# A change to a kernel

A Trainium2 kernel in Tile for eight cores. Each change is traced through the code before it is run; then its result is given, and at the end why.

## The inputs

From the reference program:

~~~python
D_MODEL = 1024
BATCH = 1
SEQ = 256
DEPTH = 2
GRID_W = 64
CTX_LEN = 256
EPS = 1e-6
N_MOD = 9
MIX_W = D_MODEL
POOL_W = MIX_W // 4
GLA_W = MIX_W // 4
ATT_W = MIX_W // 4
FNET_W = MIX_W - POOL_W - GLA_W - ATT_W
POOL_WINDOWS = (2, 4, 8, 16)
POOL_GW = POOL_W // len(POOL_WINDOWS)
GLA_HEADS = 4
GLA_DV = GLA_W // GLA_HEADS
GLA_DK = GLA_DV // 2
GLA_RANK = 16
GLA_TAU = 16.0
GLA_CHUNK = 64
ATT_HD = 64
ATT_QH = ATT_W // ATT_HD
ATT_KVH = 2
ATT_GROUP = ATT_QH // ATT_KVH
ROPE_FREQS = ATT_HD // 4
ROPE_THETA = 10000.0
Q_BLOCK = 128
FNET_HEADS = 4
FNET_HD = FNET_W // FNET_HEADS
D_FF = 2816
PROJ_SIZES = (POOL_W,
              GLA_HEADS * GLA_DK, GLA_HEADS * GLA_DK, GLA_W, GLA_RANK, GLA_RANK, GLA_W,
              ATT_QH * ATT_HD, ATT_KVH * ATT_HD, ATT_KVH * ATT_HD,
              FNET_W)
D_IN = sum(PROJ_SIZES)
kernel_name = 'hybrid_parallel_group_diffusion_block'
_drawn_inputs = setup_float32
def setup_float32(seed: int = 0) -> dict:
    key = jax.random.key(0)
    ks = jax.random.split(key, 24)
    f32 = jnp.float32
    L, D = DEPTH, D_MODEL
    def nrm(k, shape, s):
        return jax.random.normal(k, shape, f32) * s
    return {
        'x': nrm(ks[0], (BATCH, SEQ, D), 1.0),
        'c': nrm(ks[1], (BATCH, D), 1.0),
        'ctx': nrm(ks[2], (BATCH, CTX_LEN, D), 1.0),
        'c_ctx': nrm(ks[3], (D,), 1.0),
        'w_mod': nrm(ks[4], (L, D, N_MOD * D), 0.5 * D ** -0.5),
        'b_mod': nrm(ks[5], (L, N_MOD * D), 0.01),
        'norm_g': 1.0 + nrm(ks[6], (L, 3, D), 0.02),
        'ffn_wg': nrm(ks[7], (L, 2, D, D_FF), D ** -0.5),
        'ffn_wu': nrm(ks[8], (L, 2, D, D_FF), D ** -0.5),
        'ffn_wd': nrm(ks[9], (L, 2, D_FF, D), D_FF ** -0.5),
        'w_in': nrm(ks[10], (L, D, D_IN), D ** -0.5),
        'w_out': nrm(ks[11], (L, MIX_W, D), MIX_W ** -0.5),
        'pool_w': nrm(ks[12], (L, len(POOL_WINDOWS), POOL_GW, POOL_GW), POOL_GW ** -0.5),
        'pool_scale': 1.0 + nrm(ks[13], (L, POOL_W), 0.1),
        'gla_wa': nrm(ks[14], (L, 2, GLA_RANK, GLA_HEADS * GLA_DK), GLA_RANK ** -0.5),
        'gla_ba': nrm(ks[15], (L, 2, GLA_HEADS * GLA_DK), 0.1),
        'gla_norm': 1.0 + nrm(ks[16], (L, GLA_DV), 0.02),
        'att_qnorm': 1.0 + nrm(ks[17], (L, ATT_HD), 0.02),
        'att_knorm': 1.0 + nrm(ks[18], (L, ATT_HD), 0.02),
        'fnet_w': nrm(ks[19], (L, FNET_W, FNET_W), FNET_W ** -0.5),
        'final_norm': 1.0 + nrm(ks[20], (D,), 0.02),
    }
def setup_float32(seed=0):
    import zlib
    import numpy as np
    out = dict(_drawn_inputs(seed))
    spreads = {}
    factors = {'b_mod': 4.073,
     'norm_g': 5.725,
     'pool_scale': 2.929,
     'gla_ba': 8.0,
     'gla_norm': 8.0,
     'att_qnorm': 8.0,
     'att_knorm': 8.0,
     'final_norm': 2.955}
    for name, (base, spread) in spreads.items():
        noise = np.random.default_rng([zlib.crc32(name.encode()), seed]).standard_normal(out[name].shape)
        drawn = base * np.exp(spread * noise) if base else spread * noise
        out[name] = __import__('jax').numpy.asarray(drawn.astype(out[name].dtype))
    for name, factor in factors.items():
        out[name] = (out[name] * factor).astype(out[name].dtype)
    return out
def setup_inputs():
    return {k: jnp.asarray(v).astype(jnp.bfloat16) for k, v in setup_float32(0).items()}
~~~

## The kernel

This version passes the check below. Parts that the changes do not touch are left out, as marked.

~~~python
import heapq
import ml_dtypes
import numpy as np
from concourse import bass, mybir
from concourse.kernels.custom_comms.mesh import tile_mesh_einops_device
BF = mybir.dt.bfloat16
HF = mybir.dt.float16
HS = 64.0
F32 = mybir.dt.float32
I32 = mybir.dt.int32
ACT = mybir.ActivationFunctionType
ALU = mybir.AluOpType
AX = mybir.AxisListType
GROUPS = [list(range(8))]
EPS = 1e-6
EPS_HI = float(np.float32(EPS).astype(ml_dtypes.bfloat16))
EPS_LO = EPS - EPS_HI
ALLC = ("core_a", "core_b", "hbm")
FT = [(0, 128), (128, 128), (256, 96)]
STREAMS = ("C", "L")
def input_shard_spec():
    return {
        "x": (None, ALLC, None),
        "ctx": (None, ALLC, None),
        "ffn_wg": (None, None, None, ALLC),
        "ffn_wu": (None, None, None, ALLC),
        "ffn_wd": (None, None, ALLC, None),
    }
# ... lines 29 to 80 left out
    half = np.zeros((2, 128, 2))
# ... lines 82 to 98 left out
def kernel(tc, ins, outs, dbg=None):
    nc = tc.nc
    pid = nc.sync.partition_id()
    head, half = pid // 2, pid % 2
    consts = {k: nc.inline_tensor(v, name="cst_" + k) for k, v in _constants().items()}
    const32 = nc.inline_tensor(_constants32(), name="cst_f32")
    with tc.sbuf_pool(name="cst", bufs=1) as cp, \
# ... lines 106 to 108 left out
        def const(shape, dt, name):
            return cp.tile(shape, dt, name=name)
        def bank(dt=F32, cols=512, parts=128):
            return pp.tile([parts, cols], dt, name="bank", tag="bank", bufs=8)
        def wtile(shape, name, bufs=2, dt=BF):
            return wp.tile(shape, dt, name=name, tag=name, bufs=bufs)
        def act(shape, dt, name, bufs=1):
            return ap.tile(shape, dt, name=name, tag=name, bufs=bufs)
        def dump(name, ap_):
            if dbg is not None:
                dbg(nc, name, ap_)
        stage = const([72, 128], BF, "stage")
        nc.scalar.dma_start(out=stage[0:8, :], in_=ins["c"][0].rearrange("(a b) -> a b", b=128))
        nc.scalar.dma_start(out=stage[8:16, :], in_=ins["c_ctx"][:].rearrange("(a b) -> a b", b=128))
        identb = const([128, 128], BF, "identb")
        nc.scalar.dma_start(out=identb[:], in_=consts["ident"][:])
        xrows = const([64, 1024], BF, "xrows")
        nc.scalar.dma_start(out=xrows[0:32, :], in_=ins["ctx"][0])
        nc.scalar.dma_start(out=xrows[32:64, :], in_=ins["x"][0])
        identh = const([128, 128], HF, "identh")
        nc.gpsimd.tensor_copy(identh[:], identb[:])
        wmods = []
        for l, lo, n in ((0, 0, 3), (0, 3072, 6), (1, 0, 3), (1, 3072, 6)):
            wmods.append([l, lo, n, None])
        def wm_tile(k):
            l, lo, n, _ = wmods[k]
            wmods[k][3] = cp.tile([128, 8, n * 128], BF, name=f"wmod{k}", tag=f"wmod{k % 2}", bufs=1)
            return wmods[k][3]
        def wm_src(k):
            l, lo, n, _ = wmods[k]
            return ins["w_mod"][l, :, bass.ds(pid * (n * 128) + lo, n * 128)].rearrange("(c p) n -> p c n", p=128)
        nc.sync.dma_start(out=wm_tile(0)[:], in_=wm_src(0))
        nc.sync.dma_start(out=stage[16:64, :], in_=ins["norm_g"][:].rearrange("l j (a b) -> (l j a) b", b=128))
        bst = const([72, 2, 128], BF, "bst")
        nc.sync.dma_start(out=bst[:], in_=ins["b_mod"][:].rearrange("l (a b) -> a l b", b=128))
        nc.sync.dma_start(out=stage[64:72, :], in_=ins["final_norm"][:].rearrange("(a b) -> a b", b=128))
        last_pe, held = [None], [None]
        def mm(*args, **kw):
            last_pe[0] = nc.tensor.matmul(*args, **kw)
            return last_pe[0]
        def ld(out, in_):
            i = nc.sync.dma_start(out=out, in_=in_)
            if held[0] is not None:
                tc.add_manual_dep(i.ins, held[0].ins.name,
                                  mybir.DependencyInfo(mybir.DependencyClass.Sync, mybir.DependencyReason.DATA), reason="pace")
        def load_wmod(k):
            t, src = wm_tile(k), wm_src(k)
            n = 2 if wmods[k][2] == 3 else 4
            for h in range(n):
                w = 8 // n
                ld(out=t[:, w * h:w * h + w, :], in_=src[:, w * h:w * h + w, :])
                yield
# ... lines 161 to 176 left out
        for _ in range(2):
# ... lines 178 to 185 left out
        def load_mix(l):
# ... lines 187 to 192 left out
            small = wtile([128, 1], "small")
            nc.vector.memset(small[:], 1.0)
            ld(out=small[0:32, 0:1], in_=ins["gla_norm"][l, bass.ds(half * 32, 32)].unsqueeze(1))
            ld(out=small[64:96, 0:1], in_=ins["pool_scale"][l, bass.ds(pid * 32, 32)].unsqueeze(1))
            bd = wtile([128, 96], "bd")
            nc.vector.memset(bd[:], 0.0)
            ld(out=bd[0:64, 0:32], in_=ins["pool_w"][l].rearrange("h c d -> (h c) d")[bass.ds(head * 64, 64), bass.ds(half * 32, 32)])
            ld(out=bd[64:128, 32:96], in_=consts["cds"][:].rearrange("q a b -> (q a) b")[bass.ds(half * 64, 64), :])
            gq = wtile([128, 2, 64], "gq")
            ld(out=gq[:, 0, :], in_=ins["att_qnorm"][l].partition_broadcast(128))
            ld(out=gq[:, 1, :], in_=ins["att_knorm"][l].partition_broadcast(128))
            m = mixw[l] = dict(wa=wa, smallb=small, bd=bd, gq=gq)
            yield
            w_in = ins["w_in"][l]
            wc = wtile([128, 8, 320], "wc")
            wt = wtile([128, 8, 256], "wt")
            m.update(wc=wc, wt=wt)
            def cols(dst, lo, n):
                ld(out=dst, in_=w_in[:, bass.ds(lo, n) if not isinstance(lo, int) else slice(lo, lo + n)]
                                  .rearrange("(c p) n -> p c n", p=128))
            cols(wc[:, :, 0:32], 768, 32)
            cols(wc[:, :, 32:64], pid * 32 + 800, 32)
            yield
            cols(wc[:, :, 64:96], head * 32 + 256, 32)
            cols(wc[:, :, 128:160], head * 32 + 384, 32)
            yield
            cols(wt[:, :, 0:64], head * 64 + 1056, 64)
            cols(wt[:, :, 64:128], (head // 2) * 64 + 1312, 64)
            yield
            cols(wt[:, :, 128:192], (head // 2) * 64 + 1440, 64)
            cols(wt[:, :, 192:224], pid * 32 + 512, 32)
            yield
            cols(wt[:, :, 224:256], head * 64 + (1 - half) * 32 + 512, 32)
            cols(wc[:, :, 192:256], head * 64, 64)
            yield
            cols(wc[:, :, 256:320], head * 64 + 1568, 64)
            yield
            wo = wtile([128, 1024], "wo")
            nc.gpsimd.memset(wo[32:64, :], 0.0)
            wo2 = wtile([64, 1024], "wo2")
            w_out = ins["w_out"][l]
            ld(out=wo[0:32, :], in_=w_out[bass.ds(pid * 32 + 256, 32), :])
            ld(out=wo[64:96, :], in_=w_out[bass.ds(pid * 32, 32), :])
            ld(out=wo2[:], in_=w_out[bass.ds(head * 64 + 512, 64), :])
            yield
            wof = wtile([128, 2, 1024], "wof", 1)
# ... lines 239 to 268 left out
        def prep_cols(l):
            wc = mixw[l]["wc"]
            nc.gpsimd.tensor_copy(wc[:, :, 96:128], wc[:, :, 64:96])
            nc.gpsimd.tensor_copy(wc[:, :, 160:192], wc[:, :, 128:160])
# ... lines 273 to 296 left out
        big_warm = const([128, 512], HF, "big_warm")
# ... lines 298 to 306 left out
        def first_transposes():
            px = bank(BF, 1024)
            for c in range(8):
                nc.tensor.transpose(px[:, 64 * c:64 * c + 64], xrows[:, 128 * c:128 * c + 128], identb[0:64, 0:64])
            for s, name in enumerate(STREAMS):
                x[name] = const([128, 8, 32], F32, "x" + name)
                nc.vector.tensor_copy(x[name][:], px[:, 0:512].rearrange("p (c t) -> p c t", c=8)[:, :, 32 * s:32 * s + 32])
            pn = bank(BF, 1024)
            nc.tensor.transpose(pn[:, 0:72], stage[:, :], identb[0:72, 0:72])
            nc.tensor.transpose(pn[:, 72:144], bst[:, 0, :], identb[0:72, 0:72])
            nc.tensor.transpose(pn[:, 144:216], bst[:, 1, :], identb[0:72, 0:72])
            nc.vector.tensor_copy(gains[:], pn[:, 0:216])
        def bmod(l):
            return gains[:, 72 + 72 * l:144 + 72 * l]
# ... lines 321 to 323 left out
        def compute_mod(k):
            l, lo, n, w = wmods[k]
            pm = bank()
            for b in range(n):
                for c in range(8):
                    mm(pm[:, 2 * b:2 * b + 2], w[:, c, 128 * b:128 * b + 128], sc[:, :, c],
                                     start=c == 0, stop=c == 7)
            mine = const([128, 2 * n], F32, f"modmine{k}")
            mine_copy[0] = nc.vector.tensor_copy(mine[:], pm[:, 0:2 * n])
            allm = const([128, 8, 2 * n], F32, f"modall{k}")
            tile_mesh_einops_device(tc, allm[:], mine[:], repeat="R p f -> S p R f", replica_groups=GROUPS, stream="M")
            wmods[k][3] = allm
        def finish_mod(k):
            l, lo, n, allm = wmods[k]
            b0 = lo // 128
            nc.vector.tensor_tensor(mod[l][:, b0:b0 + 8 * n, :], allm[:].rearrange("p r (b s) -> p (r b) s", s=2),
                                    bmod(l)[:, b0:b0 + 8 * n].unsqueeze(2).broadcast_to([128, 8 * n, 2]), op=ALU.add)
        def mods(l, j, s):
            if (l, j, s) not in modd:
                si = STREAMS.index(s)
                m = mod[l]
                a = const([128, 8], F32, f"A{l}{j}{s}")
                nc.vector.scalar_tensor_tensor(a[:], m[:, 24 * j + 8:24 * j + 16, si], 1.0,
                                               gains[:, 16 + 24 * l + 8 * j:24 + 24 * l + 8 * j], op0=ALU.add, op1=ALU.mult)
                sh = const([128, 8], F32, f"S{l}{j}{s}")
                nc.vector.tensor_copy(sh[:], m[:, 24 * j:24 * j + 8, si])
                g = const([128, 8], F32, f"G{l}{j}{s}")
                nc.vector.tensor_scalar(g[:], m[:, 24 * j + 16:24 * j + 24, si], 1.0 if j == 1 else 0.5 * HS, None, op0=ALU.mult)
                modd[l, j, s] = (a, sh, g)
            return modd[l, j, s]
        def all_mods(l, js):
            for j in js:
                for s in STREAMS:
                    mods(l, j, s)
        def bc_t(v8):
            return v8.unsqueeze(2).broadcast_to([128, 8, 32])
        def bc_c(v32):
            return v32.unsqueeze(1).broadcast_to([128, 8, 32])
# ... lines 362 to 397 left out
        def bc_t(v8):
            return v8.unsqueeze(2).broadcast_to([128, 8, 32])
        def bc_c(v32):
            return v32.unsqueeze(1).broadcast_to([128, 8, 32])
        full, got, hids = {}, {}, {}
        def gather(s, h):
            full[s] = act([128, 8, 8, 32], HF, "full" + s)
            tile_mesh_einops_device(tc, full[s][:], h[:], repeat="R p c t -> S p c R t", replica_groups=GROUPS, stream=s)
        def norm_gather(s, l, j, T, by_act):
            a, sh, _ = mods(l, j, s)
            xa = act([128, 8, 32], F32, "xa" + s)
            nc.vector.tensor_tensor(xa[:], x[s][:], bc_t(a[:]), op=ALU.mult)
            r = yield from norm_stats(s, T, by_act)
            nc.vector.tensor_tensor(xa[:], xa[:], bc_c(r[:]), op=ALU.mult)
            yield T + (1.8 if by_act else 2.85)
            h = act([128, 8, 32], HF, "h" + s)
            nc.vector.tensor_tensor(h[:], xa[:], bc_t(sh[:]), op=ALU.add)
            dump(f"h{l}{j}{s}", h)
            gather(s, h)
        def scatter(s, gate, mats, T):
            part = act([128, 8, 8, 32], HF, "part" + s)
            n, early = len(mats), 3
            pds = {}
            def products(oc, ks):
                if oc not in pds:
                    pds[oc] = bank()
                for k in ks:
                    lhs, rhs = mats[k]
                    mm(pds[oc][:, 0:256], lhs(oc), rhs, start=k == 0, stop=k == n - 1)
            for oc in range(early):
                products(oc, range(n - 1))
            yield T + 0.131 * (n - 1) * early
            for oc in range(8):
                products(oc, range(n - 1, n) if oc < early else range(n))
                yield T + 0.131 * ((n - 1) * max(early, oc + 1) + oc + 1)
                src = pds[oc][:, 0:256].rearrange("p (s t) -> p s t", s=8)
                if oc % 3:
                    nc.scalar.activation(part[:, oc, :, :], src, ACT.Copy, scale=gate[:, oc:oc + 1])
                else:
                    nc.vector.tensor_scalar(part[:, oc, :, :], src, gate[:, oc:oc + 1], None, op0=ALU.mult)
            got[s] = act([128, 8, 8, 32], HF, "got" + s)
            tile_mesh_einops_device(tc, got[s][:], part[:],
                                    rearrange="R p c S t -> S p R c t", replica_groups=GROUPS, stream=s)
        def reduce_add(s, T):
            ps = bank()
            for r in range(8):
                mm(ps[:, 0:256], identh[:], got[s][:, r, :, :].rearrange("p c t -> p (c t)"), start=r == 0, stop=r == 7)
            yield T + 1.1
            xs = x[s]
            nc.vector.tensor_tensor(xs[:].rearrange("p c t -> p (c t)"), xs[:].rearrange("p c t -> p (c t)"), ps[:, 0:256], op=ALU.add)
            yield T + 1.5
        def ffn(s, l, j, T):
            wg, wu, wd = ffnw[l, j]
            hid, h = act([128, 3, 256], HF, "hid" + s), full[s]
            for f, (lo, m) in enumerate(FT):
                pg = bank()
                for g, w in ((0, wg), (1, wu)):
                    for c in range(8):
                        mm(pg[0:m, 256 * g:256 * g + 256], w[:, c, lo:lo + m], flat(h, c), start=c == 0, stop=c == 7)
                    yield T + 2.3 * f + 1.15 * g + 1.15
                sg = act([128, 256], F32, "sg" + s)
                nc.scalar.activation(sg[0:m, :], pg[0:m, 0:256], ACT.Silu)
                nc.vector.scalar_tensor_tensor(hid[0:m, f, :], sg[0:m, :], 1.0 / HS, pg[0:m, 256:512], op0=ALU.mult, op1=ALU.mult)
            yield T + 7.1
            gate = mods(l, 0 if j == 0 else 2, s)[2]
            yield from scatter(s, gate, [(lambda oc, f=f, m=m: wd[0:m, f, 128 * oc:128 * oc + 128], hid[0:m, f, :])
                                         for f, (lo, m) in enumerate(FT)], T + 7.1)
            R = T + (12.0 if (s, l, j) == ("L", 1, 0) else 13.4)
            yield R
            yield from reduce_add(s, R)
            dump(f"x{l}{'ac'[j]}{s}", x[s])
        def flat(h, c):
            return h[:, c, :, :].rearrange("p r t -> p (r t)")
        kt_keep, vv_keep = {}, {}
        big = {}
        for k, shp, dt in (("cn", [128, 2, 256], BF), ("sn", [128, 2, 256], BF), ("pool", [128, 2, 256], BF), ("mask", [128, 768], BF),
                           ("dec", [128, 12 * 128 + 4], HF), ("sel", [128, 256], HF), ("half", [128, 2], F32)):
            big[k] = const(shp, dt, "big_" + k)
        def load_big():
            ld(out=big["dec"][:], in_=consts["dec"][:])
            yield
            ld(out=big["mask"][:], in_=consts["mask"][:])
            ld(out=big["sel"][:], in_=consts["sel"][bass.ds(half * 128, 128), :])
            ld(out=big["half"][:], in_=consts["half"][bass.ds(half * 128, 128), :])
            yield
            ld(out=big["cn"][:], in_=consts["cn"][:].rearrange("(t p) n -> p t n", p=128))
            ld(out=big["sn"][:], in_=consts["sn"][:].rearrange("(t p) n -> p t n", p=128))
            ld(out=big["pool"][:], in_=consts["pool"][:].rearrange("h a b -> (h a) b")[bass.ds(head * 256, 256), :]
                              .rearrange("(t p) n -> p t n", p=128))
            yield
        rTs = {s: const([65, 256], HF, "rT" + s) for s in STREAMS}
        for s in STREAMS:
            nc.vector.memset(rTs[s][64:65, :], 1.0)
        ys = {s: const([128, 256], HF, "y" + s) for s in STREAMS}
        for s in STREAMS:
            nc.vector.memset(ys[s][32:64, :], 0.0)
        kz = {s: const([128, 2, 2, 64], HF, "kz" + s) for s in STREAMS}
        for s in STREAMS:
            nc.vector.memset(kz[s][:], 0.0)
        vvs = {s: const([128, 2, 192], HF, "vv" + s) for s in STREAMS}
        for s in STREAMS:
            nc.vector.memset(vvs[s][:, :, 64:128], 1.0)
        state = const([64, 9, 64], F32, "state")
        nc.vector.memset(state[:, 0, :], 0.0)
        def mix(s, l, with_out, T):
            m = mixw[l]
            wc, wt, h = m["wc"], m["wt"], full[s]
            lat = s == "L"
            def cm(dst, lo, n):
                for c in range(8):
                    mm(dst, wc[:, c, lo:lo + n], flat(h, c), start=c == 0, stop=c == 7)
            def tm(t):
                for c in range(8):
                    mm(p4v[:, t, :], flat(h, c)[:, 128 * t:128 * t + 128], wt[:, c, :], start=c == 0, stop=c == 7)
            p3 = bank()
            cm(p3[0:64, 0:256], 0, 64)
            yield T + 0.9
            rT = rTs[s]
            nc.scalar.copy(rT[0:64, :], p3[0:64, 0:256])
            p4 = bank()
            p4v = p4[:].rearrange("p (t n) -> p t n", t=2)
            tm(0)
            yield T + 1.5
            pz = bank()
            for t in range(2):
                mm(pz[:, 64 * t:64 * t + 64], rT[:, 128 * t:128 * t + 128], m["wa"][:], start=True, stop=True)
            if with_out:
                eo = act([64, 256], F32, "eo" + s)[32:64, :]
                nc.gpsimd.tensor_scalar(eo, rT[32:64, :], 3e4, -43.0, op0=ALU.min, op1=ALU.max)
            yield T + 1.75
            ab = act([128, 128], F32, "ab" + s)
            nc.scalar.activation(ab[:], pz[:, 0:128], ACT.Abs)
            tm(1)
            yield T + 2.2
            nc.scalar.activation(ab[:], ab[:], ACT.Exp, scale=-1.0)
            yield T + 2.55
            nc.scalar.activation(ab[:], ab[:], ACT.Ln, bias=1.0)
            yield T + 2.7
            p2 = bank()
            cm(p2[:, 0:256], 64, 128)
            yield T + 2.9
            ls = act([128, 128], HF, "ls" + s)
            nc.vector.scalar_tensor_tensor(ls[:], pz[:, 0:128], 0.0, ab[:], op0=ALU.min, op1=ALU.subtract)
            sq = act([128, 2, 128], F32, "asq" + s)
            nc.scalar.activation(sq[:], p4v[:, :, 0:128], ACT.Square)
            yield T + 3.2
            vv = vvs[s]
            vv_keep[s] = vv
            nc.scalar.copy(vv[:].rearrange("p t (a d) -> p t a d", a=3)[:, :, 0:3:2, :],
                           p4v[:, :, 128:256].rearrange("p t (a d) -> p t a d", a=2))
            ss = act([128, 4], F32, "ass" + s)
            nc.vector.tensor_reduce(ss[:], sq[:].rearrange("p t (k d) -> p (t k) d", k=2), axis=AX.X, op=ALU.add)
            yield T + 3.5
            dmat = big["dec"][:, 0:1536].rearrange("p (g l i) -> p g l i", g=4, l=3)
            dtot = big["dec"][:, 1536:1540]
            pe0, pe1 = bank(), bank() if with_out else None
            for lv in range(3 if with_out else 1):
                for g in (2, 3, 0, 1) if with_out else (2, 3):
                    for t in range(2):
                        lt = ls[:, 64 * t + 32 * (g % 2):64 * t + 32 * (g % 2) + 32]
                        rows = slice(32 * g, 32 * g + 32)
                        dst = pe1[rows, 128 * t:128 * t + 128] if lv == 2 else pe0[rows, 256 * lv + 128 * t:256 * lv + 128 * t + 128]
                        mm(dst, lt, dmat[:, g, lv, :], start=True, stop=True, tile_position=(0, 32 * g))
                if lv == 0:
                    for dd in range(2):
                        for t in range(2):
                            tt = t if dd == 0 else 1 - t
                            mm(pz[32 * dd:32 * dd + 32, 256 + 2 * tt:258 + 2 * tt], ls[:, 64 * t + 32 * dd:64 * t + 32 * dd + 32],
                               dtot[:, 2 * dd:2 * dd + 2], start=True, stop=True, tile_position=(0, 32 * dd))
            qk = act([128, 256], HF, "qk" + s)
            nc.scalar.activation(qk[:], p2[:, 0:256], ACT.Copy, scale=vec[:, 0:1])
            yield T + 3.7
            nc.scalar.activation(ss[:], ss[:], ACT.Ln, bias=eps_ap, scale=1.0 / 64)
            yield T + 4.0
            nc.scalar.activation(ss[:], ss[:], ACT.Exp, scale=-0.5)
            yield T + 4.2
            if with_out:
# ... lines 575 to 577 left out
            lo = 0 if with_out else 64
            nc.scalar.activation(e0[lo:128, :], pe0[lo:128, 0:256], ACT.Exp)
            xr = act([128, 2, 2, 64], F32, "axr" + s)
            nc.vector.tensor_tensor(xr[:], p4v[:, :, 0:128].rearrange("p t (k d) -> p t k d", k=2),
                                    ss[:].rearrange("p (t k) -> p t k", t=2).unsqueeze(3).broadcast_to([128, 2, 2, 64]), op=ALU.mult)
            yield T + 4.5
            dec = act([64, 4], F32, "dec" + s)
            nc.scalar.activation(dec[:], pz[0:64, 256:260], ACT.Exp)
            kh = act([64, 256], HF, "kh" + s)
            nc.vector.tensor_tensor(kh[:], e0[64:128, :], qk[64:128, :], op=ALU.mult)
            if with_out:
                e2 = act([128, 256], F32, "e2" + s)
                nc.scalar.activation(e2[:], pe0[:, 256:512], ACT.Exp)
            yield T + 4.7
            qkn = act([128, 2, 2, 64], HF, "qkn" + s)
            xf = xr[:].rearrange("p t k d -> p (t k d)")
            if lat:
                t1 = act([128, 256], F32, "t1" + s)
                t2 = act([128, 256], F32, "t2" + s)
                nc.gpsimd.tensor_tensor(t1[:], xf, m["tcos"][:].rearrange("p t k d -> p (t k d)"), op=ALU.mult)
                half_of = lambda a, hb: a.rearrange("p (a b f) -> p a b f", b=2, f=16)[:, :, hb, :]
                sf = m["tsin"][:].rearrange("p t k d -> p (t k d)")
                for hb in range(2):
                    nc.vector.tensor_tensor(half_of(t2[:], hb), half_of(xf, 1 - hb), half_of(sf, hb), op=ALU.mult)
            yield T + 5.0
            pk = bank(HF, 1024)
            for t in range(2):
                nc.tensor.transpose(pk[:, 64 * t:64 * t + 64], kh[:, 128 * t:128 * t + 128], identh[0:64, 0:64])
            if with_out:
                e1 = act([128, 256], HF, "e1" + s)
                nc.scalar.activation(e1[:], pe1[:, 0:256], ACT.Exp)
            yield T + 5.1
            pkv = pk[:, 0:128].rearrange("p (t k) -> p t k", t=2)
            z = kz[s]
            for c in range(2):
                nc.vector.tensor_copy(z[64 * c:64 * c + 64, :, c, :], pkv[64 * c:64 * c + 64])
            yield T + 5.3
            if lat:
                nc.vector.tensor_tensor(qkn[:].rearrange("p t k d -> p (t k d)"), t1[:], t2[:], op=ALU.add)
            else:
                nc.vector.tensor_tensor(qkn[:].rearrange("p t k d -> p t (k d)"), xr[:].rearrange("p t k d -> p t (k d)"),
                                        m["gf"][:].rearrange("p k d -> p (k d)").unsqueeze(1).broadcast_to([128, 2, 128]), op=ALU.mult)
            if with_out:
                q0 = act([64, 256], HF, "q0" + s)
                nc.gpsimd.tensor_tensor(q0[:], e0[0:64, :], qk[0:64, :], op=ALU.mult)
            yield T + 5.5
            pkvm = bank()
            kvv = pkvm[0:64, 0:256].rearrange("p (c v) -> p c v", c=4)
            for dd in range(2):
                for c in range(4):
                    slot = c if dd == 0 else 3 - c
                    mm(kvv[32 * dd:32 * dd + 32, slot, :], z[:, c // 2, c % 2, 32 * dd:32 * dd + 32],
                       vv[:, c // 2, 128:192], start=True, stop=True, tile_position=(0, 32 * dd))
            if with_out:
                un = act([128, 256], HF, "un" + s)
                nc.scalar.copy(un[:], p1[:, 0:256])
            yield T + 5.8
            pq = bank()
            sel = big["sel"][:].rearrange("p (t i) -> p t i", t=2)
            if with_out:
                for t in range(2):
                    mm(pq[0:64, 256:384], qkn[:, t, 0, :], sel[:, t, :], start=t == 0, stop=t == 1)
            for t in range(2):
                mm(pq[0:64, 128 * t:128 * t + 128], qkn[:, t, 1, :], identh[:], start=True, stop=True)
            base = 0 if s == "C" else 4
            def state_step(c):
                nc.vector.scalar_tensor_tensor(state[:, base + c + 1, :], state[:, base + c, :], dec[:, c:c + 1], kvv[:, c, :],
                                               op0=ALU.mult, op1=ALU.add)
            state_step(0)
            yield T + 6.1
            qkT = act([64, 384], HF, "qkT" + s)
            nq = 384 if with_out else 256
            nc.scalar.copy(qkT[:, 0:nq], pq[0:64, 0:nq])
            kt_keep[s] = qkT
            if not with_out:
                for c in range(1, 4):
                    yield T + 6.1 + 0.33 * c
                    state_step(c)
                return
            qs = [act([64, 256], dt, f"qt{k}" + s) for k, dt in enumerate((BF, HF))]
            ks = [act([64, 256], dt, f"kt{k}" + s) for k, dt in enumerate((BF, HF))]
            nc.vector.scalar_tensor_tensor(qs[0][:], e2[0:64, :], 1e16, qk[0:64, :], op0=ALU.min, op1=ALU.mult)
            state_step(1)
            yield T + 6.3
            pg = bank()
            for t in range(2):
                mm(pg[:, 96 * t:96 * t + 96], un[:, 128 * t:128 * t + 128], m["bd"][:], start=True, stop=True)
            yield T + 6.5
            nc.vector.scalar_tensor_tensor(ks[0][:], e2[64:128, :], 1e16, qk[64:128, :], op0=ALU.min, op1=ALU.mult)
            state_step(2)
            gg = act([128, 2, 96], HF, "gg" + s)
            nc.scalar.copy(gg[:].rearrange("p t n -> p (t n)"), pg[:, 0:192])
            yield T + 6.6
            srcs = ["L", "C"] if lat else ["C"]
            nk = 256 * len(srcs)
            psc = bank()
            for i, so in enumerate(srcs):
                mm(psc[:, 256 * i:256 * i + 256], qkT[:, 256:384], kt_keep[so][:, 0:256], start=True, stop=True)
            nc.scalar.activation(eo, eo, ACT.Exp, scale=-1.0)
            yield T + 6.8
            nc.vector.tensor_tensor(qs[1][:], e1[0:64, :], qk[0:64, :], op=ALU.mult)
            state_step(3)
            nc.vector.tensor_tensor(ks[1][:], e1[64:128, :], qk[64:128, :], op=ALU.mult)
            yield T + 7.0
            nm = act([128, 1], F32, "nm" + s)
            nc.vector.tensor_reduce(nm[:], psc[:, 0:nk], axis=AX.X, op=ALU.max, negate=True)
            sb = act([64, 4, 64], HF, "sb" + s)
            nc.scalar.copy(sb[0:32, :, :], state[0:32, base:base + 4, :])
            nc.scalar.copy(sb[32:64, :, :], state[32:64, base:base + 4, :][:, ::-1, :])
            py = bank()
            for t in range(2):
                mm(py[64:96, 0:256], gg[:, t, 0:32], big["pool"][:, t, :], start=t == 0, stop=t == 1, tile_position=(0, 64))
            for t in range(2):
                mm(py[96:128, 0:256], gg[:, t, 32:64], big["cn"][:, t, :], start=t == 0, stop=False, tile_position=(0, 96))
                mm(py[96:128, 0:256], gg[:, t, 64:96], big["sn"][:, t, :], start=False, stop=t == 1, tile_position=(0, 96))
            half_q = lambda a, dd: a.rearrange("p (c h i) -> p c h i", h=2, i=32)[:, :, 1 - dd, :]
            pas = [bank(), bank()]
            for dd in range(2):
                dk = slice(32 * dd, 32 * dd + 32)
                for t in range(2):
                    cols = slice(128 * t, 128 * t + 128)
                    mm(pas[dd][:, cols], ks[0][dk, cols], qs[0][dk, cols], start=True, stop=True)
            for dd in range(2):
                dk = slice(32 * dd, 32 * dd + 32)
                for t in range(2):
                    cols = slice(128 * t, 128 * t + 128)
                    mm(pas[dd][:, 256 + 64 * t:320 + 64 * t], ks[1][dk, cols], half_q(qs[1][dk, cols], dd), start=True, stop=True)
            yield T + 7.5
            ams = []
            for dd in range(2):
                a = act([128, 384], HF, f"am{dd}" + s)
                nc.vector.tensor_tensor(a[:], pas[dd][:, 0:384], big["mask"][:, 384 * dd:384 * dd + 384], op=ALU.mult)
                ams.append(a)
            yield T + 7.7
            pr = act([128, 512], HF, "pr" + s)
            nc.scalar.activation(pr[:, 0:nk], psc[:, 0:nk], ACT.Exp, bias=nm[:])
            yield T + 7.9
            po = bank()
            for c in range(4):
                mm(po[0:64, 64 * c:64 * c + 64], sb[:, c, :], q0[:, 64 * c:64 * c + 64], start=c == 0, stop=False,
                   skip_group_check=True)
            for dd in range(2):
                for t in range(2):
                    dst = po[0:64, 128 * t:128 * t + 128]
                    mm(dst, vv[:, t, 128:192], ams[dd][:, 128 * t:128 * t + 128], start=False, stop=False, skip_group_check=True)
                    mm(half_q(dst, dd), vv[:, t, 128:192], ams[dd][:, 256 + 64 * t:320 + 64 * t], start=False, stop=t == 1 and dd == 1,
                       skip_group_check=True)
            y = ys[s]
            nc.vector.tensor_scalar(y[64:128, :], py[64:128, 0:256], m["small"][64:128, 0:1], None, op0=ALU.mult)
            yield T + 8.4
            ppt = bank(HF, 1024)
            for k in range(nk // 128):
                nc.tensor.transpose(ppt[:, 128 * k:128 * k + 128], pr[:, 128 * k:128 * k + 128], identh[:])
            nc.scalar.activation(eo, eo, ACT.Ln, bias=1.0)
            yield T + 8.7
            prT = act([128, 512], HF, "prT" + s)
            nc.scalar.copy(prT[:, 0:nk], ppt[:, 0:nk])
            yield T + 8.9
            osq = act([64, 256], BF, "osq" + s)
            nc.scalar.activation(osq[:], po[0:64, 0:256], ACT.Square)
            yield T + 9.2
            nc.scalar.activation(eo, eo, ACT.Exp, scale=-1.0)
            nc.gpsimd.tensor_tensor(eo, eo, rT[32:64, :], op=ALU.mult)
            pat = bank()
            for k in range(nk // 128):
                mm(pat[:, 0:128], vv_keep[srcs[k // 2]][:, k % 2, 0:128],
                   prT[:, 128 * k:128 * k + 128], start=k == 0, stop=k == nk // 128 - 1)
            yield T + 9.4
            pss = bank()
            mm(pss[0:32, 0:256], ones64[:], osq[:], start=True, stop=True)
            yield T + 9.7
            rs = act([32, 256], F32, "rs" + s)
            nc.scalar.activation(rs[:], pss[0:32, 0:256], ACT.Ln, bias=eps_ap[0:32])
            rec = act([128, 128], F32, "rec" + s)[64:128, :]
            nc.vector.reciprocal(rec, pat[64:128, 0:128])
            yield T + 10.0
            y2 = act([64, 2, 128], HF, "y2" + s)
            for q in range(2):
                nc.vector.scalar_tensor_tensor(y2[:, q, :], pat[0:64, 0:128], big["half"][0:64, q:q + 1], rec, op0=ALU.mult, op1=ALU.mult)
            yield T + 10.2
            nc.scalar.activation(rs[:], rs[:], ACT.Exp, scale=-0.5)
            og = act([32, 256], F32, "og" + s)
            nc.vector.tensor_tensor(og[:], po[0:32, 0:256], eo, op=ALU.mult)
            yield T + 10.6
            nc.vector.scalar_tensor_tensor(y[0:32, :], rs[:], m["small"][0:32, 0:1], og[:], op0=ALU.mult, op1=ALU.mult)
            dump(f"y{l}{s}", y)
            wo, wo2 = m["wo"], m["wo2"]
            yield from scatter(s, mods(l, 1, s)[2], [(lambda oc: wo2[:, 128 * oc:128 * oc + 128], y2[:].rearrange("p q t -> p (q t)")),
                                                     (lambda oc: wo[:, 128 * oc:128 * oc + 128], y[:])], T + 10.7)
            yield T + MIX - 6.2
            yield from reduce_add(s, T + MIX - 6.2)
            dump(f"x{l}b{s}", x[s])
        FFN, MIX, LAG = 21.6, 22.0, 10.8
        def table(T, name):
            yield T
            nc.scalar.preload_act_table_set(name)
        def stream(s):
            lat = s == "L"
            T = 22.0 + (LAG if lat else 0.0)
            yield T
            for l in range(2):
                yield from ffn(s, l, 0, T)
                T += FFN
                yield from norm_gather(s, l, 1, T - 6.65, lat)
                yield T
                if l == 1 and not lat:
                    yield from mix(s, l, False, T)
                    return
                yield from mix(s, l, True, T)
                T += MIX
                yield from norm_gather(s, l, 2, T - 4.8, not lat or l == 1)
                yield T
                yield from ffn(s, l, 1, T)
                T += FFN
                if l == 0:
                    yield from norm_gather(s, 1, 0, T - 6.65, False)
                    yield T
            xa = act([128, 8, 32], F32, "xaL")
# ... lines 796 to 807 left out
            allrows = cp.tile([32, 8, 1024], BF, name="allrows", tag="wmod1", bufs=1)
            tile_mesh_einops_device(tc, allrows[:], rows[:], repeat="R p f -> S p R f", replica_groups=GROUPS, stream="L")
            nc.sync.dma_start(out=outs[0][0].rearrange("(r p) f -> p r f", p=32), in_=allrows[:])
        def chain(*gens):
            for g in gens:
                yield from g
        def take(g, n):
            for _ in range(n):
                yield next(g, None)
        def loads():
            mix0 = load_mix(0)
            pieces = chain(load_wmod(1), take(mix0, 7), load_big(), mix0, load_ffn(0, 1), load_wmod(2), load_wmod(3),
                           load_ffn(1, 0), load_mix(1), load_ffn(1, 1))
            for T, n in ((22.3, 4), (26.6, 5), (34.8, 5), (45.2, 4), (52.3, 4), (58.5, 5), (69.5, 4), (77.5, 6), (88.0, 6),
                         (98.5, 7), (110.0, 9)):
                for k in range(n):
                    yield T + 0.9 * k
                    held[0] = last_pe[0]
                    next(pieces, None)
            for _ in pieces:
                pass
# ... lines 829 to 860 left out
        ET = mybir.EngineType
# ... lines 862 to 902 left out
~~~

## The check

Each version is built for the chip and then run in the instruction-level simulator with its race detector on. The run must end, and the outputs must be finite and agree with the reference within bounds. A version can fail by a data race, a semaphore race, a deadlock, NaN or inf, wrong values, a read of memory that it has not written, or a refusal by the build. The simulator fills memory that was never written with NaN and refuses most reads of bytes that still belong to an earlier tile. Tile gives a tile its slot at its first write; tiles of one tag take their slots in the order in which the code first writes them, while other ready work may be reordered; a deadlock over slots is found when the kernel is built.

## Change 1, to the kernel above

~~~diff
--- before.py
+++ after.py
@@ -146,6 +146,9 @@
         def mm(*args, **kw):
             last_pe[0] = nc.tensor.matmul(*args, **kw)
             return last_pe[0]
+        def fill(b, n, cols=512):
+            for _ in range(n):
+                nc.tensor.matmul(b[:, 0:cols], identh[:], big_warm[:, 0:cols], start=True, stop=True)
         def ld(out, in_):
             i = nc.sync.dma_start(out=out, in_=in_)
             if held[0] is not None:
@@ -219,7 +222,7 @@
             cols(wt[:, :, 0:64], head * 64 + 1056, 64)
             cols(wt[:, :, 64:128], (head // 2) * 64 + 1312, 64)
             yield
-            cols(wt[:, :, 128:192], (head // 2) * 64 + 1440, 64)
+            cols(wt[:, :, 64:128], (head // 2) * 64 + 1440, 64)
             cols(wt[:, :, 192:224], pid * 32 + 512, 32)
             yield
             cols(wt[:, :, 224:256], head * 64 + (1 - half) * 32 + 512, 32)
@@ -438,8 +441,9 @@
             got[s] = act([128, 8, 8, 32], HF, "got" + s)
             tile_mesh_einops_device(tc, got[s][:], part[:],
                                     rearrange="R p c S t -> S p R c t", replica_groups=GROUPS, stream=s)
-        def reduce_add(s, T):
+        def reduce_add(s, T, nfill=0):
             ps = bank()
+            fill(ps, nfill)
             for r in range(8):
                 mm(ps[:, 0:256], identh[:], got[s][:, r, :, :].rearrange("p c t -> p (c t)"), start=r == 0, stop=r == 7)
             yield T + 1.1
@@ -451,6 +455,8 @@
             hid, h = act([128, 3, 256], HF, "hid" + s), full[s]
             for f, (lo, m) in enumerate(FT):
                 pg = bank()
+                if f == 0 and (l, j) == (1, 1):
+                    fill(pg, 12)
                 for g, w in ((0, wg), (1, wu)):
                     for c in range(8):
                         mm(pg[0:m, 256 * g:256 * g + 256], w[:, c, lo:lo + m], flat(h, c), start=c == 0, stop=c == 7)
@@ -464,7 +470,7 @@
                                          for f, (lo, m) in enumerate(FT)], T + 7.1)
             R = T + (12.0 if (s, l, j) == ("L", 1, 0) else 13.4)
             yield R
-            yield from reduce_add(s, R)
+            yield from reduce_add(s, R, 8 if (l, j) == (1, 1) else 0)
             dump(f"x{l}{'ac'[j]}{s}", x[s])
         def flat(h, c):
             return h[:, c, :, :].rearrange("p r t -> p (r t)")
@@ -494,9 +500,9 @@
         kz = {s: const([128, 2, 2, 64], HF, "kz" + s) for s in STREAMS}
         for s in STREAMS:
             nc.vector.memset(kz[s][:], 0.0)
-        vvs = {s: const([128, 2, 192], HF, "vv" + s) for s in STREAMS}
+        kz = {s: const([128, 2, 2, 64], HF, "kz" + s) for s in STREAMS}
         for s in STREAMS:
-            nc.vector.memset(vvs[s][:, :, 64:128], 1.0)
+            nc.vector.memset(kz[s][:], 0.0)
         state = const([64, 9, 64], F32, "state")
         nc.vector.memset(state[:, 0, :], 0.0)
         def mix(s, l, with_out, T):
@@ -510,6 +516,7 @@
                 for c in range(8):
                     mm(p4v[:, t, :], flat(h, c)[:, 128 * t:128 * t + 128], wt[:, c, :], start=c == 0, stop=c == 7)
             p3 = bank()
+            fill(p3, 6 if lat and l == 1 else 3)
             cm(p3[0:64, 0:256], 0, 64)
             yield T + 0.9
             rT = rTs[s]
@@ -541,10 +548,9 @@
             sq = act([128, 2, 128], F32, "asq" + s)
             nc.scalar.activation(sq[:], p4v[:, :, 0:128], ACT.Square)
             yield T + 3.2
-            vv = vvs[s]
+            vv = act([128, 2, 128], HF, "vv" + s)
             vv_keep[s] = vv
-            nc.scalar.copy(vv[:].rearrange("p t (a d) -> p t a d", a=3)[:, :, 0:3:2, :],
-                           p4v[:, :, 128:256].rearrange("p t (a d) -> p t a d", a=2))
+            nc.scalar.copy(vv[:], p4v[:, :, 128:256])
             ss = act([128, 4], F32, "ass" + s)
             nc.vector.tensor_reduce(ss[:], sq[:].rearrange("p t (k d) -> p (t k) d", k=2), axis=AX.X, op=ALU.add)
             yield T + 3.5
@@ -601,11 +607,19 @@
                     nc.vector.tensor_tensor(half_of(t2[:], hb), half_of(xf, 1 - hb), half_of(sf, hb), op=ALU.mult)
             yield T + 5.0
             pk = bank(HF, 1024)
+            pkf = pk[:].bitcast(F32)
+            fill(pkf, 2)
             for t in range(2):
                 nc.tensor.transpose(pk[:, 64 * t:64 * t + 64], kh[:, 128 * t:128 * t + 128], identh[0:64, 0:64])
             if with_out:
                 e1 = act([128, 256], HF, "e1" + s)
                 nc.scalar.activation(e1[:], pe1[:, 0:256], ACT.Exp)
+                qs = [act([64, 256], dt, f"qt{k}" + s) for k, dt in enumerate((BF, HF))]
+                ks = [act([64, 256], dt, f"kt{k}" + s) for k, dt in enumerate((BF, HF))]
+                nc.gpsimd.tensor_tensor(qs[1][:], e1[0:64, :], qk[0:64, :], op=ALU.mult)
+                nc.gpsimd.tensor_tensor(ks[1][:], e1[64:128, :], qk[64:128, :], op=ALU.mult)
+                q0 = act([64, 256], HF, "q0" + s)
+                nc.gpsimd.tensor_tensor(q0[:], e0[0:64, :], qk[0:64, :], op=ALU.mult)
             yield T + 5.1
             pkv = pk[:, 0:128].rearrange("p (t k) -> p t k", t=2)
             z = kz[s]
@@ -617,22 +631,21 @@
             else:
                 nc.vector.tensor_tensor(qkn[:].rearrange("p t k d -> p t (k d)"), xr[:].rearrange("p t k d -> p t (k d)"),
                                         m["gf"][:].rearrange("p k d -> p (k d)").unsqueeze(1).broadcast_to([128, 2, 128]), op=ALU.mult)
-            if with_out:
-                q0 = act([64, 256], HF, "q0" + s)
-                nc.gpsimd.tensor_tensor(q0[:], e0[0:64, :], qk[0:64, :], op=ALU.mult)
             yield T + 5.5
             pkvm = bank()
+            fill(pkvm, 2)
             kvv = pkvm[0:64, 0:256].rearrange("p (c v) -> p c v", c=4)
             for dd in range(2):
                 for c in range(4):
                     slot = c if dd == 0 else 3 - c
                     mm(kvv[32 * dd:32 * dd + 32, slot, :], z[:, c // 2, c % 2, 32 * dd:32 * dd + 32],
-                       vv[:, c // 2, 128:192], start=True, stop=True, tile_position=(0, 32 * dd))
+                       vv[:, c // 2, 64:128], start=True, stop=True, tile_position=(0, 32 * dd))
             if with_out:
                 un = act([128, 256], HF, "un" + s)
                 nc.scalar.copy(un[:], p1[:, 0:256])
             yield T + 5.8
             pq = bank()
+            fill(pq, 2)
             sel = big["sel"][:].rearrange("p (t i) -> p t i", t=2)
             if with_out:
                 for t in range(2):
@@ -654,8 +667,6 @@
                     yield T + 6.1 + 0.33 * c
                     state_step(c)
                 return
-            qs = [act([64, 256], dt, f"qt{k}" + s) for k, dt in enumerate((BF, HF))]
-            ks = [act([64, 256], dt, f"kt{k}" + s) for k, dt in enumerate((BF, HF))]
             nc.vector.scalar_tensor_tensor(qs[0][:], e2[0:64, :], 1e16, qk[0:64, :], op0=ALU.min, op1=ALU.mult)
             state_step(1)
             yield T + 6.3
@@ -671,13 +682,12 @@
             srcs = ["L", "C"] if lat else ["C"]
             nk = 256 * len(srcs)
             psc = bank()
+            fill(psc, 2)
             for i, so in enumerate(srcs):
                 mm(psc[:, 256 * i:256 * i + 256], qkT[:, 256:384], kt_keep[so][:, 0:256], start=True, stop=True)
             nc.scalar.activation(eo, eo, ACT.Exp, scale=-1.0)
             yield T + 6.8
-            nc.vector.tensor_tensor(qs[1][:], e1[0:64, :], qk[0:64, :], op=ALU.mult)
             state_step(3)
-            nc.vector.tensor_tensor(ks[1][:], e1[64:128, :], qk[64:128, :], op=ALU.mult)
             yield T + 7.0
             nm = act([128, 1], F32, "nm" + s)
             nc.vector.tensor_reduce(nm[:], psc[:, 0:nk], axis=AX.X, op=ALU.max, negate=True)
@@ -692,6 +702,7 @@
                 mm(py[96:128, 0:256], gg[:, t, 64:96], big["sn"][:, t, :], start=False, stop=t == 1, tile_position=(0, 96))
             half_q = lambda a, dd: a.rearrange("p (c h i) -> p c h i", h=2, i=32)[:, :, 1 - dd, :]
             pas = [bank(), bank()]
+            fill(pas[0], 2)
             for dd in range(2):
                 dk = slice(32 * dd, 32 * dd + 32)
                 for t in range(2):
@@ -710,50 +721,58 @@
                 ams.append(a)
             yield T + 7.7
             pr = act([128, 512], HF, "pr" + s)
-            nc.scalar.activation(pr[:, 0:nk], psc[:, 0:nk], ACT.Exp, bias=nm[:])
+            den = act([128, 1], F32, "den" + s)
+            nc.scalar.activation(pr[:, 0:nk], psc[:, 0:nk], ACT.Exp, bias=nm[:], accum_out=den[:])
+            yield T + 7.75
+            nc.vector.reciprocal(den[:], den[:])
+            dg = act([128, 128], HF, "dg" + s)
+            nc.vector.tensor_scalar(dg[:], identh[:], den[:], None, op0=ALU.mult)
+            yield T + 7.8
+            nc.scalar.activation(eo, eo, ACT.Ln, bias=1.0)
+            nc.scalar.activation(eo, eo, ACT.Exp, scale=-1.0)
+            nc.gpsimd.tensor_tensor(eo, eo, rT[32:64, :], op=ALU.mult)
             yield T + 7.9
             po = bank()
+            fill(po, 2)
             for c in range(4):
                 mm(po[0:64, 64 * c:64 * c + 64], sb[:, c, :], q0[:, 64 * c:64 * c + 64], start=c == 0, stop=False,
                    skip_group_check=True)
             for dd in range(2):
                 for t in range(2):
                     dst = po[0:64, 128 * t:128 * t + 128]
-                    mm(dst, vv[:, t, 128:192], ams[dd][:, 128 * t:128 * t + 128], start=False, stop=False, skip_group_check=True)
-                    mm(half_q(dst, dd), vv[:, t, 128:192], ams[dd][:, 256 + 64 * t:320 + 64 * t], start=False, stop=t == 1 and dd == 1,
+                    mm(dst, vv[:, t, 64:128], ams[dd][:, 128 * t:128 * t + 128], start=False, stop=False, skip_group_check=True)
+                    mm(half_q(dst, dd), vv[:, t, 64:128], ams[dd][:, 256 + 64 * t:320 + 64 * t], start=False, stop=t == 1 and dd == 1,
                        skip_group_check=True)
             y = ys[s]
-            nc.vector.tensor_scalar(y[64:128, :], py[64:128, 0:256], m["small"][64:128, 0:1], None, op0=ALU.mult)
+            nc.scalar.activation(y[64:128, :], py[64:128, 0:256], ACT.Copy, scale=m["small"][64:128, 0:1])
             yield T + 8.4
-            ppt = bank(HF, 1024)
+            ppt = bank()
+            fill(ppt, 1)
             for k in range(nk // 128):
-                nc.tensor.transpose(ppt[:, 128 * k:128 * k + 128], pr[:, 128 * k:128 * k + 128], identh[:])
-            nc.scalar.activation(eo, eo, ACT.Ln, bias=1.0)
-            yield T + 8.7
+                mm(ppt[:, 128 * k:128 * k + 128], pr[:, 128 * k:128 * k + 128], dg[:], start=True, stop=True)
+            yield T + 8.6
+            osq = act([64, 256], BF, "osq" + s)
+            nc.scalar.activation(osq[:], po[0:64, 0:256], ACT.Square)
+            yield T + 8.9
             prT = act([128, 512], HF, "prT" + s)
             nc.scalar.copy(prT[:, 0:nk], ppt[:, 0:nk])
-            yield T + 8.9
-            osq = act([64, 256], BF, "osq" + s)
-            nc.scalar.activation(osq[:], po[0:64, 0:256], ACT.Square)
-            yield T + 9.2
-            nc.scalar.activation(eo, eo, ACT.Exp, scale=-1.0)
-            nc.gpsimd.tensor_tensor(eo, eo, rT[32:64, :], op=ALU.mult)
-            pat = bank()
-            for k in range(nk // 128):
-                mm(pat[:, 0:128], vv_keep[srcs[k // 2]][:, k % 2, 0:128],
-                   prT[:, 128 * k:128 * k + 128], start=k == 0, stop=k == nk // 128 - 1)
-            yield T + 9.4
+            yield T + 9.0
             pss = bank()
+            fill(pss, 2)
             mm(pss[0:32, 0:256], ones64[:], osq[:], start=True, stop=True)
-            yield T + 9.7
+            yield T + 9.3
             rs = act([32, 256], F32, "rs" + s)
             nc.scalar.activation(rs[:], pss[0:32, 0:256], ACT.Ln, bias=eps_ap[0:32])
-            rec = act([128, 128], F32, "rec" + s)[64:128, :]
-            nc.vector.reciprocal(rec, pat[64:128, 0:128])
+            yield T + 9.4
+            pat = bank()
+            fill(pat, 2)
+            for k in range(nk // 128):
+                mm(pat[0:64, 0:128], vv_keep[srcs[k // 2]][:, k % 2, 0:64],
+                   prT[:, 128 * k:128 * k + 128], start=k == 0, stop=k == nk // 128 - 1)
             yield T + 10.0
             y2 = act([64, 2, 128], HF, "y2" + s)
-            for q in range(2):
-                nc.vector.scalar_tensor_tensor(y2[:, q, :], pat[0:64, 0:128], big["half"][0:64, q:q + 1], rec, op0=ALU.mult, op1=ALU.mult)
+            nc.vector.tensor_tensor(y2[:], pat[0:64, 0:128].unsqueeze(1).broadcast_to([64, 2, 128]),
+                                    big["half"][0:64, :].unsqueeze(2).broadcast_to([64, 2, 128]), op=ALU.mult)
             yield T + 10.2
             nc.scalar.activation(rs[:], rs[:], ACT.Exp, scale=-0.5)
             og = act([32, 256], F32, "og" + s)
@@ -765,7 +784,7 @@
             yield from scatter(s, mods(l, 1, s)[2], [(lambda oc: wo2[:, 128 * oc:128 * oc + 128], y2[:].rearrange("p q t -> p (q t)")),
                                                      (lambda oc: wo[:, 128 * oc:128 * oc + 128], y[:])], T + 10.7)
             yield T + MIX - 6.2
-            yield from reduce_add(s, T + MIX - 6.2)
+            yield from reduce_add(s, T + MIX - 6.2, 8 if l == 1 else 0)
             dump(f"x{l}b{s}", x[s])
         FFN, MIX, LAG = 21.6, 22.0, 10.8
         def table(T, name):
~~~

### Trace

1. Hunks in order.
- `fill(b, n, cols)`: n matmuls of `identh` by `big_warm` into a PSUM bank.
- `load_mix`: the load from column `(head // 2) * 64 + 1440` now goes to `wt[:, :, 64:128]`, not `128:192`.
- `reduce_add` gains `nfill`; `ffn` fills `pg` for (1, 1).
- The `vvs` constants go; `kz` is made and zeroed a second time.
- `mix`: fills on p3, pk (through a F32 bitcast), pkvm, pq, psc, pas[0], po, ppt, pss and pat.
- `vv` becomes an `act` tile [128, 2, 128] under tag `"vv" + s`, copied whole from `p4v[:, :, 128:256]`; its GLA readers move from 128:192 to 64:128.
- `qs`, `ks`, `q0` move up; `qs[1]`, `ks[1]` go to gpsimd.
- Softmax: `accum_out=den[:]`, reciprocal, `dg`, matmul by `dg` in place of the transposes; the sigmoid chain on `eo` moves earlier.
- `y[64:128]` moves to ScalarE; `pat` narrows to 64 partitions; `y2` is one tensor_tensor.

2. `fill`. The matmul has K=128, M=128, N=512 fp32, which is 2 KiB, one bank. Does it spoil a group that follows? With M=128 it sets bits over all four quadrants. In `po` the next matmul is c=0 with `start=True` on `po[0:64, ...]`. The Trainium skill's PSUM page states that such a matmul clears the bits of the whole 2 KiB bank over the quadrants written, so c=1..3 and the `start=False` products find clear bits on columns not yet written and overwrite. The fill's data is not summed in. In p3, pg, psc, pss, pat and ppt each region read is first written by a `start=True` product. All of these are TensorE writes, which land in program order. The lines that write `big_warm` lie in 298 to 306, left out; it is not guessed at.

3. `pk` is [128, 1024] HF, 2048 bytes per partition; the F32 bitcast is [128, 512]. The two transposes write columns 0:128 as HF, and `pkv` reads only those. This closes.

4. `wt` loads. The tile is `wtile([128, 8, 256], "wt")`. Writes printed in the changed `load_mix`, in order:
- `wt[:, :, 0:64]` from head*64+1056 (attention q);
- `wt[:, :, 64:128]` from (head//2)*64+1312 (attention k);
- `wt[:, :, 64:128]` from (head//2)*64+1440 (attention v);
- `wt[:, :, 192:224]` from pid*32+512;
- `wt[:, :, 224:256]` from head*64+(1-half)*32+512.

The offsets follow from PROJ_SIZES: 256+128+128+256+16+16+256 = 1056 for q, +256 = 1312 for k, +128 = 1440 for v. So the v weights land on top of the k weights; two DMAs to the same bytes of one tile are a tracked write after write, so no race. Which line now writes columns 128:192? None printed does: the sum of ranges is 0:128 and 192:256.

5. Who reads 128:192? `tm(t)` issues `mm(p4v[:, t, :], flat(h, c)[:, 128 * t:128 * t + 128], wt[:, c, :], ...)`, with all 256 columns as the moving operand. First trip: stream C, l=0, t=0, c=0 reads `wt[:, 0, 0:256]`, of which 64 columns have no writer; the middle trip c=4 and last trip c=7 read the same gap at their own c. The tile has `bufs=2`, tag `wt`, and the first use at l=0 takes a fresh slot, so those bytes are never-written memory, held as NaN. At l=1 the other slot has the same gap. Could an unseen line fill it? `prep_cols` prints two copies inside `wc` only. `load_mix`'s left-out head, lines 187 to 192, comes before `wt` is created. Lines 239 to 268 are left out, and nothing printed suggests a writer there; before the change these columns had exactly one loader, the moved line.

6. Where would the result go? `p4v[:, t, 128:192]` becomes NaN, and `nc.scalar.copy(vv[:], p4v[:, :, 128:256])` copies it to `vv[:, :, 0:64]`, the attention values. `pat` multiplies them by `prT`, `y2` scales, `scatter` sends them to all cores, and `reduce_add` puts them in `x`. The outputs would be NaN if the run went that far. Independently, columns 64:128 hold v in place of k, so the attention keys would be wrong as well.

7. `kz` twice. Both come from `cp` (`bufs=1`) under the same names. Does the second overwrite the first while it is in use? The first pair is only memset; `mix` closes over the name, which is bound to the second pair, itself fully zeroed. If the slot is shared, the second first-write waits only for the first memset. Dead code, no fault.

8. `vv` at `bufs=1`. L's mix at l=0 reads `vv_keep["C"]`, and C's l=1 mix writes a new tile under that tag. C reaches l=1 mix at about 22+21.6+22+21.6+21.6 = 108.8, while L's l=0 mix ends near 76.4, so the reads are traced before the new write and the slot passes on after them. `kt_keep` already lives this way under `qkT`. All 128 columns are written by the single copy. No cycle.

9. `qs`, `ks`, `q0` on gpsimd: operands `e1`, `e0`, `qk` are SBUF tiles, so no PSUM touch. `ks[1]` takes inputs at partition 64 and writes at 0; the Trainium skill does not say whether GpSimd may shift its output start. It is left as a lesser doubt. All three are written before `po` and `pas` read them; `not with_out` returns first.

10. Softmax: `den` is written by the Exp's accumulator, inverted, and used as a per-partition scalar for `dg`; `pr.T @ dg` gives the normalised transpose. The shapes [128, 128] fit, with nk=512 in one fp32 bank. `y2` has one PSUM input and one SBUF input, legal on VectorE. The `eo` chain keeps Exp, Ln, Exp, multiply in order. `y[64:128]` by `scale=m["small"][64:128, 0:1]` uses a per-partition pointer, a form ScalarE takes.

11. Weighing. The gap in `wt` is certain on every schedule and is met at the first `tm(0)` of stream C, layer 0, before any attention arithmetic. The displaced k weights would give wrong values only later, and the NaN is a consequence of the unwritten read. The forecast is a failure, first as a read of memory never written, with NaN in the outputs as the alternative form of the same fault.

Verdict before the run: it reads memory that it has not written, or goes out of bounds (chance of passing: 2 in 100).

### Result

The version read memory that it had not written, or went out of bounds.

~~~text
concourse.bass_interp.WorkerFailure: Worker process crashed during simulation: 2 (exit code 1), 3 (exit code 1), 4 (exit code 1), 5 (exit code 1), 6 (exit code 1), 7 (exit code 1), 8 (exit code 1)
Worker 2 raised RuntimeError: Attempt to read data for sbuf tensor wt_419 (id: 76) accessed memory that's partially uninitialized
(The other workers' errors are in this exception's `raised`, and on stderr.)
~~~

## Trying a fix

Steps 4 and 5 already found it. The message's `wt_419`, "partially uninitialized" on worker 2, is the `wt` tile whose columns 128:192 lost their loader. The load from 1440 must go back there, which also keeps the attention keys of 1312 in 64:128.

~~~diff
--- before.py
+++ after.py
@@ -223,5 +223,5 @@
             cols(wt[:, :, 64:128], (head // 2) * 64 + 1312, 64)
             yield
-            cols(wt[:, :, 64:128], (head // 2) * 64 + 1440, 64)
+            cols(wt[:, :, 128:192], (head // 2) * 64 + 1440, 64)
             cols(wt[:, :, 192:224], pid * 32 + 512, 32)
             yield
~~~

The five loads then cover all 256 columns of `wt` once, and `vv` receives attention values in 0:64 and GLA values in 64:128, as its new readers expect. Nothing is added in space. The crash hid all later lines of `mix`: the scale for `y[64:128]`, the `accum_out` sum and the fills are untried. The second `kz` pair is zeroed too and looks harmless. These doubts weigh little. Chance of passing: 90 in 100.

The patched version passed the check.

The pass confirms that the moved slice was the fault, and the patch cures it; nothing of what the change set out to do is given up. The patched version was not run on a chip. The forecast's "The crash hid all later lines of `mix`" does not reach every one of "the fills": `fill(p3, ...)` precedes `tm(0)` in the code. Of the two `kz` pairs the first is only zeroed and never read, while `mix` uses the second. No run tested any hunk alone.

## Why change 1 failed

The rule comes from the check: memory that was never written is filled with NaN, and a version can fail by a read of it, as this one does in `tm(t)`. Before the change five loads with disjoint slices filled `wt`, and that alone protected `tm(t)`. A chip would be harmed (not run): whatever bytes SBUF held would serve as weights into `p4v[:, t, 128:192]`, which is copied to `vv`, and by the code's offsets the keys would come from v weights.

The trace in hindsight. The forecast was right. Steps 4 and 5 decided it: the list of column ranges left 128:192 without a writer, and `tm` reads all 256. The offsets 1056, 1312 and 1440 recount correctly from PROJ_SIZES.

Step 5's "At l=1 the other slot has the same gap" follows from the printed loads, though the message, which names one tile, does not show it. Step 2 is false in one clause, without effect on the verdict: in `po` the four products over `c` together write all 256 columns, so only c=1..3 find clear bits and overwrite, while the later products of `vv` by `ams` find the bits set and add, as the code needs.

Step 5 left lines 239 to 268 open and step 2 the writers of `big_warm`. The first result settles the former, since the tile was indeed unwritten, and the pass of the patched version shows that the fills met no unwritten part of `big_warm`. Step 9's doubt about the shifted output start of `ks[1]` is smaller than it says: the Q7 cores of a Pool compute instruction are counted from the start partition of the operand, and the patched version passed with that line in it.

To carry over. When a change edits one of several loads that fill a tile by column slices, list every slice again and compare their union with the columns that the readers take.
